# Conv layer's layer-norm: mean, squares and reciprocal deviation moved into PSUM banks, with the background modulation schedule and the split-engine choice adjusted

A Trainium2 kernel in Tile, reviewed for correctness before it was run.

## The reference

~~~python
import jax, jax.numpy as jnp
from jax import lax
import numpy as np
D_MODEL = 2048
BATCH = 1
SEQ = 256
DEPTH = 4
GRID_W = 64
CTX_LEN = 256
N_MIXERS = 3
D_BRANCH = D_MODEL
NORM_EPS = 1e-6
FOURIER_GROUPS = 8
HEAD_DIM = 64
N_HEADS = D_BRANCH // HEAD_DIM
N_KV_HEADS = 4
GQA_GROUP = N_HEADS // N_KV_HEADS
WINDOW = 128
BLOCK = 128
BAND = 3 * BLOCK
ROPE_BASE = 10000.0
ATTN_SCALE = HEAD_DIM ** -0.5
NEG_INF = -1e30
ATTN_IN = (N_HEADS + 2 * N_KV_HEADS) * HEAD_DIM + D_BRANCH
CONV_WIDTH = 31
N_FOURIER_LAYERS = (DEPTH + 2) // 3
N_ATTN_LAYERS = (DEPTH + 1) // 3
N_CONV_LAYERS = DEPTH // 3
kernel_name = 'hybrid_fourier_window_conformer_dit'
def rms_norm(x, g):
    xf = x.astype(jnp.float32)
    y = xf * lax.rsqrt(jnp.mean(xf * xf, axis=-1, keepdims=True) + NORM_EPS)
    return (y * g.astype(jnp.float32)).astype(x.dtype)
def layer_norm(x, g, b):
    xf = x.astype(jnp.float32)
    mu = jnp.mean(xf, axis=-1, keepdims=True)
    var = jnp.mean(jnp.square(xf - mu), axis=-1, keepdims=True)
    y = (xf - mu) * lax.rsqrt(var + NORM_EPS) * g.astype(jnp.float32) + b.astype(jnp.float32)
    return y.astype(x.dtype)
def ada_modulation(cond, w, b):
    m = jax.nn.silu(cond) @ w + b
    return jnp.split(m, 3, axis=-1)
def axial_rope_tables(n_tokens):
    rows = n_tokens // GRID_W
    row = jnp.repeat(jnp.arange(rows), GRID_W).astype(jnp.float32)
    col = jnp.tile(jnp.arange(GRID_W), rows).astype(jnp.float32)
    quarter = HEAD_DIM // 4
    inv_freq = ROPE_BASE ** (-jnp.arange(quarter, dtype=jnp.float32) / quarter)
    ang_r = row[:, None] * inv_freq[None, :]
    ang_c = col[:, None] * inv_freq[None, :]
    ang = jnp.concatenate([ang_r, ang_r, ang_c, ang_c], axis=-1)
    return jnp.cos(ang), jnp.sin(ang)
def apply_rope(x, cos, sin):
    n = x.shape[1]
    bshape = (1, n) + (1,) * (x.ndim - 3) + (HEAD_DIM,)
    xf = x.astype(jnp.float32)
    xr = xf.reshape(x.shape[:-1] + (2, 2, HEAD_DIM // 4))
    rot = jnp.stack([-xr[..., 1, :], xr[..., 0, :]], axis=-2).reshape(x.shape)
    return (xf * cos.reshape(bshape) + rot * sin.reshape(bshape)).astype(x.dtype)
def fourier_mix(h, w_in, w_out):
    b, n, _ = h.shape
    u, z = jnp.split(h @ w_in, 2, axis=-1)
    ug = u.reshape(b, n, FOURIER_GROUPS, D_BRANCH // FOURIER_GROUPS).astype(jnp.float32)
    mixed = jnp.fft.fft2(ug, axes=(1, 3), norm='ortho').real
    y = mixed.reshape(b, n, D_BRANCH).astype(h.dtype) * jax.nn.silu(z)
    return y @ w_out
def conformer_conv_mix(h, w_in, dw_w, dw_b, ln_g, ln_b, w_out):
    a, a_gate, z = jnp.split(h @ w_in, 3, axis=-1)
    g = a * jax.nn.sigmoid(a_gate)
    pad = CONV_WIDTH // 2
    y = lax.conv_general_dilated(
        g, dw_w[:, None, :].astype(g.dtype), window_strides=(1,),
        padding=[(pad, pad)], dimension_numbers=('NWC', 'WIO', 'NWC'),
        feature_group_count=D_BRANCH) + dw_b
    y = jax.nn.silu(layer_norm(y, ln_g, ln_b))
    return (y * jax.nn.silu(z)) @ w_out
def split_qkvz(h, w_in):
    b, n, _ = h.shape
    proj = h @ w_in
    q_end = N_HEADS * HEAD_DIM
    k_end = q_end + N_KV_HEADS * HEAD_DIM
    v_end = k_end + N_KV_HEADS * HEAD_DIM
    q = proj[..., :q_end].reshape(b, n, N_KV_HEADS, GQA_GROUP, HEAD_DIM)
    k = proj[..., q_end:k_end].reshape(b, n, N_KV_HEADS, HEAD_DIM)
    v = proj[..., k_end:v_end].reshape(b, n, N_KV_HEADS, HEAD_DIM)
    z = proj[..., v_end:]
    return q, k, v, z
def sink_softmax(s, sink):
    s_sink = jnp.broadcast_to(sink[None, :, :, None, None], s.shape[:-1] + (1,))
    p = jax.nn.softmax(jnp.concatenate([s, s_sink], axis=-1), axis=-1)
    return p[..., :-1]
def window_attention_mix(h, hc, w_in, sink, w_out, cos, sin, with_ctx_out):
    b, n, _ = h.shape
    n_ctx = hc.shape[1]
    n_blocks = n // BLOCK
    q, k, v, z = split_qkvz(h, w_in)
    qc, kc, vc, zc = split_qkvz(hc, w_in)
    q = apply_rope(q, cos, sin) * ATTN_SCALE
    k = apply_rope(k, cos, sin)
    sink = sink.reshape(N_KV_HEADS, GQA_GROUP).astype(jnp.float32)
    pad = ((0, 0), (BLOCK, BLOCK), (0, 0), (0, 0))
    kp = jnp.pad(k, pad)
    vp = jnp.pad(v, pad)
    q_off = jnp.arange(BLOCK)[:, None]
    k_off = jnp.arange(BAND)[None, :] - BLOCK
    rel_ok = jnp.abs(q_off - k_off) <= WINDOW
    def block(bi):
        start = bi * BLOCK
        qb = lax.dynamic_slice_in_dim(q, start, BLOCK, axis=1)
        kb = lax.dynamic_slice_in_dim(kp, start, BAND, axis=1)
        vb = lax.dynamic_slice_in_dim(vp, start, BAND, axis=1)
        kpos = start + k_off
        valid = rel_ok & (kpos >= 0) & (kpos < n)
        s_loc = jnp.einsum('bqhgd,bkhd->bhgqk', qb, kb).astype(jnp.float32)
        s_loc = jnp.where(valid, s_loc, NEG_INF)
        s_ctx = jnp.einsum('bqhgd,bkhd->bhgqk', qb, kc).astype(jnp.float32)
        p = sink_softmax(jnp.concatenate([s_loc, s_ctx], axis=-1), sink).astype(v.dtype)
        return (jnp.einsum('bhgqk,bkhd->bqhgd', p[..., :BAND], vb)
                + jnp.einsum('bhgqk,bkhd->bqhgd', p[..., BAND:], vc))
    o = lax.map(block, jnp.arange(n_blocks))
    o = jnp.moveaxis(o, 0, 1).reshape(b, n, D_BRANCH)
    out = (o * jax.nn.silu(z)) @ w_out
    if not with_ctx_out:
        return out, None
    s_c = jnp.einsum('bqhgd,bkhd->bhgqk', qc * ATTN_SCALE, kc).astype(jnp.float32)
    p_c = sink_softmax(s_c, sink).astype(vc.dtype)
    oc = jnp.einsum('bhgqk,bkhd->bqhgd', p_c, vc).reshape(b, n_ctx, D_BRANCH)
    out_c = (oc * jax.nn.silu(zc)) @ w_out
    return out, out_c
def setup_inputs(seed: int = 0) -> dict:
    key = jax.random.key(seed)
    ks = jax.random.split(key, 20)
    f32 = jnp.float32
    def nrm(k, shape, s):
        return jax.random.normal(k, shape, f32) * s
    d, e = D_MODEL, D_BRANCH
    return {
        'x': nrm(ks[0], (BATCH, SEQ, d), 1.0),
        'c': nrm(ks[1], (BATCH, d), 1.0),
        'ctx': nrm(ks[2], (BATCH, CTX_LEN, d), 1.0),
        'c_ctx': nrm(ks[3], (d,), 1.0),
        'norm_g': 1.0 + nrm(ks[4], (DEPTH, d), 0.05),
        'ada_w': nrm(ks[5], (DEPTH, d, 3 * d), 0.5 * d ** -0.5),
        'ada_b': nrm(ks[6], (DEPTH, 3 * d), 0.02),
        'four_w_in': nrm(ks[7], (N_FOURIER_LAYERS, d, 2 * e), d ** -0.5),
        'four_w_out': nrm(ks[8], (N_FOURIER_LAYERS, e, d), e ** -0.5),
        'attn_w_in': nrm(ks[9], (N_ATTN_LAYERS, d, ATTN_IN), d ** -0.5),
        'attn_sink': nrm(ks[10], (N_ATTN_LAYERS, N_HEADS), 0.5),
        'attn_w_out': nrm(ks[11], (N_ATTN_LAYERS, e, d), e ** -0.5),
        'conv_w_in': nrm(ks[12], (N_CONV_LAYERS, d, 3 * e), d ** -0.5),
        'conv_dw_w': nrm(ks[13], (N_CONV_LAYERS, CONV_WIDTH, e), CONV_WIDTH ** -0.5),
        'conv_dw_b': nrm(ks[14], (N_CONV_LAYERS, e), 0.02),
        'conv_ln_g': 1.0 + nrm(ks[15], (N_CONV_LAYERS, e), 0.05),
        'conv_ln_b': nrm(ks[16], (N_CONV_LAYERS, e), 0.02),
        'conv_w_out': nrm(ks[17], (N_CONV_LAYERS, e, d), e ** -0.5),
        'final_g': 1.0 + nrm(ks[18], (d,), 0.05),
    }
def reference(x, c, ctx, c_ctx, norm_g, ada_w, ada_b, four_w_in, four_w_out,
              attn_w_in, attn_sink, attn_w_out, conv_w_in, conv_dw_w, conv_dw_b,
              conv_ln_g, conv_ln_b, conv_w_out, final_g):
    n_tokens = x.shape[1]
    cos, sin = axial_rope_tables(n_tokens)
    for i in range(DEPTH):
        kind, j = i % N_MIXERS, i // N_MIXERS
        with_ctx = i < DEPTH - 1
        shift, scale, gate = ada_modulation(c, ada_w[i], ada_b[i])
        h = rms_norm(x, norm_g[i]) * (1.0 + scale[:, None, :]) + shift[:, None, :]
        shift_c, scale_c, gate_c = ada_modulation(c_ctx, ada_w[i], ada_b[i])
        hc = rms_norm(ctx, norm_g[i]) * (1.0 + scale_c) + shift_c
        if kind == 0:
            o = fourier_mix(h, four_w_in[j], four_w_out[j])
            oc = fourier_mix(hc, four_w_in[j], four_w_out[j]) if with_ctx else None
        elif kind == 1:
            o, oc = window_attention_mix(h, hc, attn_w_in[j], attn_sink[j], attn_w_out[j],
                                         cos, sin, with_ctx)
        else:
            conv_args = (conv_w_in[j], conv_dw_w[j], conv_dw_b[j], conv_ln_g[j],
                         conv_ln_b[j], conv_w_out[j])
            o = conformer_conv_mix(h, *conv_args)
            oc = conformer_conv_mix(hc, *conv_args) if with_ctx else None
        x = x + gate[:, None, :] * o
        if with_ctx:
            ctx = ctx + gate_c * oc
    return rms_norm(x, final_g)
_drawn_inputs = setup_inputs
def setup_inputs(seed=0):
    import zlib
    import numpy as np
    out = dict(_drawn_inputs(seed))
    spreads = {}
    factors = {'ctx': 4.026,
     'norm_g': 3.09,
     'ada_b': 2.86,
     'attn_sink': 64.0,
     'conv_dw_b': 8.0,
     'conv_ln_g': 7.604,
     'conv_ln_b': 25.312}
    for name, (base, spread) in spreads.items():
        noise = np.random.default_rng([zlib.crc32(name.encode()), seed]).standard_normal(out[name].shape)
        drawn = base * np.exp(spread * noise) if base else spread * noise
        out[name] = __import__('jax').numpy.asarray(drawn.astype(out[name].dtype))
    for name, factor in factors.items():
        out[name] = (out[name] * factor).astype(out[name].dtype)
    return out
~~~

## The kernel before

This version passed the check below.

Parts that the change does not touch are left out, as marked.

~~~python
import math
from contextlib import ExitStack
import numpy as np
import concourse.bass as bass
import concourse.tile as tile
from concourse import mybir
from concourse.masks import make_identity
from concourse._compat import with_exitstack
F32 = mybir.dt.float32
F32R = mybir.dt.float32r
BF16 = mybir.dt.bfloat16
AF = mybir.ActivationFunctionType
ALU = mybir.AluOpType
AX = mybir.AxisListType
PSUM = bass.MemoryType.PSUM
P = 128
D = 2048
KT = D // P
EPS = 1e-6
TAPS = 31
PAD = TAPS // 2
SPLIT_PRIO = 300
A0U = 7.5
T0U = 6.5
T0O = 9
T1 = 14.25
T1O = 17.5
T2 = 20.25
T2Z = 21
T2O = 21
SA = 22
SV = 26
SV1 = 28
SV2 = 26
LASTK = 1
WI = 5
OWN = 1
BS = 3
BS3 = 0
JZ = 8
A0Z = 2
PB1 = 0
PB1O = 0
PB2 = 0
CSP = 15
LSP = 0
MSP = 0
T0A = 1
LNW = 4
EV3 = 2
RP = 300
RP2 = 0
FH = 300
FJ = 3
FK = 0
NS1 = 2
TZ = 3
PB3 = 4
AWB = 4
RB = 4
TB = 3
CH = 300
HPK = 6
@with_exitstack
def dit_kernel(ctx: ExitStack, tc: tile.TileContext, x, c, ctxt, c_ctx, norm_g, ada_w, ada_b,
# ... lines 66 to 69 left out
    cp = ctx.enter_context(tc.tile_pool(name="cp", bufs=1))
    wp = ctx.enter_context(tc.tile_pool(name="wp", bufs=1))
    ps_rs = ctx.enter_context(tc.tile_pool(name="ps_rs", bufs=1, space=PSUM))
    def rs_bank(n="rsb"):
        return ps_rs.tile([P, 512], F32, tag="rs", name=nm(n))
    def pool(st, name, space=None):
        kw = {} if space is None else {"space": space}
        return st.enter_context(tc.tile_pool(name=name, bufs=1, reuse_waits="tile", **kw))
    uid = [0]
# ... lines 79 to 81 left out
    def tmp(shape=(P, 512), dt=F32):
        return wp.tile(list(shape), dt, tag="tmp", bufs=TB, name=nm("tmp"))
    ident = cp.tile([P, P], F32, name="ident")
    make_identity(nc, ident)
    ones = cp.tile([P, P], F32, name="ones")
    nc.vector.memset(ones[:], 1.0)
    eps_t = cp.tile([P, 1], F32, name="eps_t")
    nc.vector.memset(eps_t[:], EPS)
    sel = cp.tile([P, 2], F32, name="sel")
    for o in range(2):
        nc.vector.tensor_reduce(sel[:, o:o + 1], ident[:, o:o + 97:32], axis=AX.X, op=ALU.add)
    sel8 = cp.tile([P, 8], F32, name="sel8")
    nc.vector.tensor_copy(sel8[:].rearrange("p (g o) -> p g o", g=4),
                          ident[:].rearrange("p (g r) -> p g r", g=4)[:, :, 0:2])
    one0 = cp.tile([P, 32], F32, name="one0")
    nc.gpsimd.memset(one0[:], 0.0)
    nc.gpsimd.memset(one0[:, 0:1], 1.0)
    csil = cp.tile([P, KT, 2], F32, name="csil")
    csil0 = cp.tile([P, 4, 32], F32, name="csil0")
    nc.gpsimd.memset(csil0[:], 0.0)
    adabT = cp.tile([P, 192], F32, name="adabT")
    ngT = cp.tile([P, 64], F32, name="ngT")
    colT = cp.tile([P, 64], F32, name="colT")
    modc = [cp.tile([P, 48, 2 if l < 2 else 1], F32, name=f"modc{l}") for l in range(4)]
    def rows_T(dst, srcs, q=nc.scalar):
        n = sum(s.shape[0] for s in srcs)
        t = tmp((P, P))
        o = 0
        for s in srcs:
# ... lines 111 to 113 left out
        nc.tensor.transpose(pt[:, :n], t[:n, :], ident[:n, :n])
        if dst is not None:
            nc.vector.tensor_copy(dst, pt[:, :n])
        return pt
    def w_rows(w, k0, c0, n=2):
        return w[k0 * P:(k0 + n) * P, c0:c0 + 512].rearrange("(k p) c -> p k c", p=P)
    def w_pairs(w, g, c0):
# ... lines 121 to 123 left out
    def w_piece(src, deint=False, lo_eng=None, n=2, prio=SPLIT_PRIO):
        pl, nb = wbox[0], 2
        if wbox[3] is not None:
            wbox[4] += 1
            if wbox[4] % 3 == 1:
                pl, nb = wbox[3], 1
        raw = pl.tile([P, 2, 512], F32, tag="raw", bufs=nb, name=nm("raw"))
        if isinstance(src, list):
            for b, v in enumerate(src):
                nc.sync.dma_start(raw[:, :, b * 256:(b + 1) * 256], v)
        else:
            nc.sync.dma_start(raw[:, 0:n, :], src)
        pl, nb = wbox[0], 2
        if wbox[1] is not None:
            wbox[2] += 1
            if wbox[2] % 3 == 1:
                pl, nb = wbox[1], 1
        hi = pl.tile([P, 2, 512], F32R, tag="whi", bufs=nb, name=nm("whi"))
        lo = pl.tile([P, 2, 512], F32R, tag="wlo", bufs=nb, name=nm("wlo"))
# ... lines 143 to 146 left out
        else:
            iv, hv, lv = raw[:], hi[:], lo[:]
        eng = lo_eng or nc.vector
        if every[0] and lo_eng is None:
            every[1] += 1
            if every[1] % every[0] == 0:
                eng = nc.gpsimd
        with tc.high_priority(offset=prio):
            parts = n if eng is nc.vector else 1
            h = iv.shape[1] // parts
            for a in range(parts):
                c = slice(a * h, (a + 1) * h)
                nc.scalar.copy(hv[:, c], iv[:, c])
                eng.tensor_sub(lv[:, c], iv[:, c], hv[:, c].bitcast(F32))
        return hi, lo
    def gemm_T(outs, piece, rhs, kts, pump=None, span=(0, KT), n=2):
        for i, kt in enumerate(kts):
            whi, wlo = piece(kt)
            for ci, (o, first) in enumerate(outs):
                for k in range(n):
                    hh, hl = rhs(kt + k)
                    a, b = whi[:, k, ci * P:(ci + 1) * P], wlo[:, k, ci * P:(ci + 1) * P]
                    st = first and kt + k == span[0]
                    mm(o, a, hh, start=st, stop=False, skip_group_check=True)
                    mm(o, a, hl, start=False, stop=False, skip_group_check=True)
                    mm(o, b, hh, start=False, stop=kt + k == span[1] - 1, skip_group_check=True)
            if pump:
                pump()
    def outs4(banks):
        return [(b[:], True) for b in banks]
    def outs2(banks):
        return [(b[:, 256 * h:256 * h + 256], h == 0) for b in banks for h in range(2)]
    def gemm_N(accs, piece, lhs, kts, pump=None):
        for i, kt in enumerate(kts):
            whi, wlo = piece(kt)
            for m, acc in enumerate(accs):
                for k in range(2):
                    hh, hl = lhs(kt + k, m)
                    st = kt + k == 0
                    mm(acc[:], hh, whi[:, k, :], start=st, stop=False)
                    mm(acc[:], hh, wlo[:, k, :], start=False, stop=False)
                    mm(acc[:], hl, whi[:, k, :], start=False, stop=kt + k == KT - 1)
            if pump:
                pump()
    def ada_tiles(k, n, j, pl, pa):
        w = 2 * P * n
        for q in range(4):
            if j == 0 and q > 1:
                aw = wp.tile([P, D // 2], F32, tag="aw", bufs=AWB, name=nm("aw"))[:].rearrange("p (k c) -> p k c", k=4)
            else:
                aw = pl.tile([P, 4, 512], F32, tag="aw", bufs=2, name=nm("aw"))
# ... lines 198 to 207 left out
        with tc.high_priority(offset=FH if j < FJ else 0):
            a = tmp()
            nc.scalar.copy(a[:, :w], pa[:, :w])
            for i in range(2 * n):
                mm(pa[:, 2 * i:2 * i + 2], a[:, i * P:(i + 1) * P], sel[:], start=True, stop=True)
            for i, c0 in enumerate((16 + k, k)):
                dst = modc[0][:, c0:c0 + n, :]
                nc.vector.tensor_add(dst, pa[:, 2 * n * i:2 * n * (i + 1)].rearrange("p (k o) -> p k o", o=2),
                                     adabT[:, c0:c0 + n].unsqueeze(2).to_broadcast([P, n, 2]))
                if i == 0:
                    nc.vector.scalar_tensor_tensor(dst, dst, 1.0, ngT[:, k:k + n].unsqueeze(2).to_broadcast([P, n, 2]),
                                                   op0=ALU.add, op1=ALU.mult)
        yield
    def ada_group(l, s, st):
        pa = acc = None
        for kt in range(KT):
            aw = st.get(l, s, kt)
            if st.pe:
                fp = pa is None
                if fp:
                    pa = psa_box[0].tile([P, 512], F32, tag="ada", name=nm("pa"))
# ... lines 229 to 231 left out
                elif fp:
                    cs = wp.tile([P, 32], F32, name="cpad")[:]
# ... lines 234 to 238 left out
            else:
                cc = csil[:, kt, 0:1]
                fd = acc is None
                if fd:
                    acc = cp.tile([P, D], F32, tag="adacc", name=nm("adacc"))
                w = D // 2
                for i in range(2):
# ... lines 246 to 248 left out
                    else:
                        ins = nc.vector.scalar_tensor_tensor(acc[:, cs], aw[i][:], cc, acc[:, cs],
                                                             op0=ALU.mult, op1=ALU.add)
                    if ada_v.behind is not None:
                        tc.add_manual_dep(ins.ins, ada_v.behind.ins.name,
                                          mybir.DependencyInfo(mybir.DependencyClass.NoSync, mybir.DependencyReason.DATA),
                                          reason="the start of a layer goes first")
                        ada_v.behind = None
            yield
        no = 2 if acc is None else 1
        if acc is not None:
            fp = pa is None
            if fp:
                pa = rs_bank("pa")
            for g in range(4):
                mm(pa[32 * g:32 * g + 32, :], one0[:], acc[:, 512 * g:512 * g + 512],
                   start=fp, stop=True, skip_group_check=True)
        a = tmp()
        nc.scalar.copy(a[:], pa[:])
        for j in range(4):
            mm(pa[:, 8 * j:8 * j + 8], a[:, j * P:(j + 1) * P], sel8[:], start=True, stop=True, skip_group_check=True)
        no = min(no, 2 if l < 2 else 1)
        dst = modc[l][:, 16 * s:16 * s + 16, 0:no]
        c0 = 48 * l + 16 * s
        for o in range(no):
# ... lines 274 to 276 left out
        if s == 1:
            g = ngT[:, 16 * l:16 * l + 16].unsqueeze(2).to_broadcast([P, 16, no])
            nc.vector.scalar_tensor_tensor(dst, dst, 1.0, g, op0=ALU.add, op1=ALU.mult)
        yield
    psa_box = [None]
    class Stream:
        def __init__(self, pe, todo):
            self.todo, self.done, self.credit, self.pe = todo, 0, 0.0, pe
            self.open, self.it = False, self.run()
            self.behind = None
        def get(self, l, s, kt):
            aw = []
            for h in range(2):
                t = wp.tile([P, D // 2], F32, tag="aw", bufs=AWB, name=nm("aw"))
# ... lines 291 to 305 left out
        def close(self):
            if self.open:
                next(self.it)
                self.open = False
        def plan(self, quarters, steps):
            self.rate = max(0.0, (4 * quarters - self.done) / steps)
            self.goal = 4 * quarters
        def step(self):
            if self.done < self.goal:
                self.pump(self.rate)
            elif self.open:
                self.close()
        def until(self, l, s):
            need = KT * (self.todo.index((l, s)) + 1)
            self.credit = 0.0
            self.pump(max(0, need - self.done))
            if self.done == need:
                self.close()
    ada_a = Stream(True, [(0, 2), (1, 0), (1, 1)])
    ada_v = Stream(False, [(1, 2)] + [(l, s) for l in (2, 3) for s in range(3)])
    def shift(l, kt, o):
        return modc[l][:, kt, o:o + 1]
    def scale(l, kt, o):
        return modc[l][:, 16 + kt, o:o + 1]
    def gate(l, kt, o):
        return modc[l][:, 32 + kt, o:o + 1]
    def rstd_bc(sc, tag="ss", first=None):
        r = wp.tile([P, 4], F32, tag="rcol", bufs=2, name=nm("rcol"))
        nc.scalar.activation(r[:, :2], sc, AF.Sqrt, bias=eps_t[:], scale=1.0 / D)
        nc.vector.reciprocal(r[:, :2], r[:, :2])
        dg = tmp()
        nc.vector.tensor_scalar(dg[:, :P], ident[:], r[:, 0:1], None, op0=ALU.mult)
        nc.scalar.mul(dg[:, P:2 * P], ident[:], r[:, 1:2])
        pt = rs_bank("prs")
        mm(pt[:, :256], ones[:], dg[:, :256], start=True, stop=True)
        if first:
            first(pt[:, :256])
        rs = cp.tile([P, 256], F32, tag=tag, name=nm("rstd"))
        nc.scalar.copy(rs[:], pt[:, :256])
        return rs
    class Stats:
        def __init__(self, tag="ss", eng=None):
            self.k, self.tag, self.eng = 0, tag, eng or nc.vector
            self.ss = cp.tile([P, 256], F32, tag=tag, name=nm("ss"))
            self.last = []
        def add(self, src):
            dst = self.ss if self.k == 0 else tmp()
            nc.scalar.square(dst[:, :256], src)
            if self.k >= KT - LASTK:
                self.last.append(dst)
            elif self.k:
                self.eng.tensor_add(self.ss[:], self.ss[:], dst[:, :256])
            self.k += 1
            if self.k == KT - LASTK:
                self.pt = rs_bank("pss")
                self.col(self.ss)
            elif self.k > KT - LASTK:
                self.col(dst)
        def col(self, t):
            for m in range(2):
                mm(self.pt[:, m:m + 1], t[:, m * P:(m + 1) * P], ones[:, 0:1],
                   start=self.k == KT - LASTK and m == 0, stop=self.k == KT, skip_group_check=True)
        def cols(self):
            return self.pt
        def rstd(self, first=None):
            return rstd_bc(self.cols()[:, 0:2], self.tag, first)
    def sqrt_table(s):
        t = wp.tile([P, 4], F32, tag="rcol", bufs=2, name=nm("warm"))
        nc.scalar.activation(t[:, 0:1], s, AF.Sqrt)
    built = [None]
    def build_h(xt, rs, l, kt, o, hh, hl):
        t = tmp()
        n = xt.shape[-1]
        nc.vector.scalar_tensor_tensor(t[:, :n], xt, scale(l, kt, o), rs, op0=ALU.mult, op1=ALU.mult)
        nc.scalar.activation(hh, t[:, :n], AF.Identity, bias=shift(l, kt, o), scale=1.0)
        built[0] = nc.vector.scalar_tensor_tensor(hl, t[:, :n], shift(l, kt, o), hh.bitcast(F32),
                                                  op0=ALU.add, op1=ALU.subtract)
    hx = [None] * KT
    def new_hx(kt):
        hx[kt] = hxp.tile([P, 2, 256], F32R, tag=f"hx{kt}", name=nm("hx"))
        return hx[kt][:, 0, :], hx[kt][:, 1, :]
    def boundary(st, l, hold=False):
        def build(kt, rs):
            build_h(xT[kt][:], rs, l, kt, 0, *new_hx(kt))
        def first(prs):
            build(0, prs)
            build(1, prs)
        with tc.high_priority(offset=CH):
            rs = st.rstd(first)
            for kt in range(2, HPK):
                build(kt, rs[:])
# ... lines 397 to 399 left out
        for kt in range(HPK, KT):
            build(kt, rs[:])
    def split(hh, hl, src):
        nc.scalar.copy(hh, src)
        nc.vector.tensor_sub(hl, src, hh.bitcast(F32))
    xT = [cp.tile([P, 256], F32, name=f"xT{k}") for k in range(KT)]
    def load_dft(pl):
        raw = tmp()
        raw2 = tmp()
        hi = pl.tile([P, 896], F32R, name=nm("dfth"))
        lo = pl.tile([P, 896], F32R, name=nm("dftl"))
# ... lines 411 to 414 left out
    def fourier_u(accs, tabs, wk, psd, ys, w, dtag):
# ... lines 416 to 418 left out
        u2 = [wk.tile([P, 512], F32, tag=f"u{m}", name=nm("u")) for m in range(len(accs) - 2)]
        for t, b in zip(u2, accs[2:]):
            nc.scalar.copy(t[:], b[:])
        for s in range(w // 256):
            if s:
                us = split_r(u2)
            bs = [psd.tile([P, 512], F32, tag=dtag, bufs=2, name=nm("pb")) for _ in range(2)]
            for g in range(2):
                yield
                for p in range(2):
                    cs = slice(g * 256 + p * P, g * 256 + p * P + P)
                    o = bs[p][:, 256 * g:256 * g + 256]
                    for m, (uh, ul) in enumerate(us):
                        mm(o, uh[:, cs], tm[0][m], start=m == 0, stop=False)
                        mm(o, uh[:, cs], tm[1][m], start=False, stop=False)
                        mm(o, ul[:, cs], tm[0][m], start=False, stop=m == 1)
            t2 = tmp()
            nc.scalar.copy(t2[:], bs[1][:])
            b = [tmp(), tmp()]
            for t, op in zip(b, (ALU.add, ALU.subtract)):
                with tc.high_priority(offset=RP2):
                    nc.vector.tensor_tensor(t[:].rearrange("p (k e g) -> p g e k", e=2, g=2),
# ... lines 441 to 443 left out
            for e, (bh, bl) in enumerate(bsp):
                if e:
                    yield
                pm = psd.tile([P, 512], F32, tag=dtag, bufs=2, name=nm("pm"))
                for q, ks in enumerate((slice(0, 258), slice(258, 512))):
                    tq = slice(e * 256 + q * P, e * 256 + q * P + P)
                    mm(pm[:, ks], th[:, tq], bh[:, ks], start=True, stop=False)
                    mm(pm[:, ks], th[:, tq], bl[:, ks], start=False, stop=False)
                    mm(pm[:, ks], tl[:, tq], bh[:, ks], start=False, stop=True)
                t3, t4 = tmp(), tmp()
                nc.scalar.copy(t3[:, :254], pm[:, 258:])
                nc.vector.tensor_add(t4[:, :254], pm[:, 2:256], t3[:, :254])
# ... lines 456 to 462 left out
    def split_r(ts, own=True):
        out = []
        for i, t in enumerate(ts):
            h, o = [rbox[0].tile([P, 512], F32R, tag="r", bufs=RB, name=nm("r")) if own or not i
                    else tmp(dt=F32R) for _ in range(2)]
            with tc.high_priority(offset=RP):
                split(h[:], o[:], t[:])
# ... lines 470 to 488 left out
    hxp = ctx.enter_context(tc.tile_pool(name="hxp", bufs=1, reuse_waits="tile"))
# ... lines 490 to 493 left out
    cT = [pc_.tile([P, 2, 256], F32, tag=f"cT{k}", name=f"cT{k}") for k in range(8)]
# ... lines 495 to 499 left out
    aw0 = pool(stp, "aw0")
    psD = pool(l0, "psD0", PSUM)
    psa_box[0] = pool(l0, "psada0", PSUM)
    psA = pool(l0, "psA0", PSUM)
    pcs = rows_T(None, [c.rearrange("o (k p) -> (o k) p", p=P),
# ... lines 505 to 508 left out
    def ada_start(j):
        return ada_tiles(*steps[j], j, aw0, psa_box[0].tile([P, 512], F32, tag="ada", name=nm("pa")))
    nat = [[], []]
    ssn = wp.tile([P, 16], F32, name="ssn")
    ssc = wp.tile([P, 4], F32, name="ssc")
    def load_nat(s, src, w, tags):
        for q in range(D // w):
            for m in range(2):
                t = hp.tile([P, w], F32, tag=tags[2 * q + m], name=nm("nat"))
                nc.sync.dma_start(t[:], src[0, m * P:(m + 1) * P, q * w:(q + 1) * w])
                nat[s].append(t)
    def to_channels(s, w):
        for i, t in enumerate(nat[s]):
# ... lines 522 to 528 left out
            if m:
                for kk in range(w // 256):
                    pt = psA.tile([P, 512], F32, tag="acc", bufs=4, name=nm("pxt"))
# ... lines 532 to 543 left out
        with tc.high_priority(offset=CH):
            nc.vector.tensor_reduce(ssc[:, 2 * s:2 * s + 2], ssn[:, 8 * s:8 * s + 8]
                                    .rearrange("p (b q) -> p b q", q=4), axis=AX.X, op=ALU.add)
            return rstd_bc(ssc[:, 2 * s:2 * s + 2], "ssc" if s else "ss")
    sq = [hxp.tile([P, 512], F32, tag=f"hx{8 + i}", name=nm("sq")) for i in range(8)]
# ... lines 549 to 560 left out
    h0 = [(hxp.tile([P, 512], F32R, tag=f"hx{k}", name=nm("hh")),
           hp.tile([P, 512], F32R, tag=f"hl{k}", name=nm("hl"))) for k in range(KT)]
    ys = [hp.tile([P, 2, 512], F32, tag=f"y{g}", name=f"y0_{g}") for g in range(8)]
# ... lines 564 to 573 left out
    for o in range(2):
# ... lines 575 to 579 left out
        for cg in range(4):
            if cg % 2:
                next(nxt)
            banks = [psA.tile([P, 512], F32, tag="acc", bufs=4, name=nm("accz")) for _ in range(2)]
# ... lines 584 to 599 left out
    for j, (k0, n) in enumerate(steps):
# ... lines 601 to 603 left out
        for cg in range(4):
# ... lines 605 to 608 left out
            accs = [psA.tile([P, 512], F32, tag="acc", bufs=4, name=nm("accz")) for _ in range(4)]
# ... lines 610 to 631 left out
    def split_y0(kt):
        yh[kt] = (hxp.tile([P, 512], F32R, tag=f"hx{kt}", name=nm("yh")),
                  hp.tile([P, 512], F32R, tag=f"hl{kt}", name=nm("yl")))
# ... lines 635 to 643 left out
    for cg in range(4):
        accs = [psA.tile([P, 512], F32, tag="acc", bufs=4, name=nm("accu")) for _ in range(4)]
# ... lines 646 to 671 left out
    for cg in range(4):
        accs = [psA.tile([P, 512], F32, tag="acc", bufs=4, name=nm("acco")) for _ in range(4)]
# ... lines 674 to 699 left out
    hc = [hp.tile([P, 2, 2, 256], F32R, tag=f"hc{k}", name=f"hc{k}") for k in range(8)]
# ... lines 701 to 706 left out
    ropet = wk.tile([P, 2, 2, 2, 64], F32, name="ropet")
# ... lines 708 to 710 left out
    maskb = wk.tile([P, 2, P], BF16, name="maskb")
    nc.vector.tensor_copy(maskb[:], mraw[:, :256].rearrange("p (m k) -> p m k", m=2))
    identb = wk.tile([P, P], BF16, name="identb")
    nc.vector.tensor_copy(identb[:], ident[:])
    sk1 = wk.tile([1, 32], F32, name="sk1")
    nc.scalar.dma_start(sk1[:], attn_sink)
    def do_rope(dst, src, heads, m, which):
        cosb = ropet[:, m, which, 0, :].unsqueeze(1).to_broadcast([P, heads, 64])
        sv = ropet[:, m, which, 1, :].rearrange("p (a b i) -> p a b i", a=2, b=2)
# ... lines 720 to 736 left out
    def accA(n):
        return psA.tile([P, 512], F32, tag="acc", bufs=3, name=nm(n))
    def psT(n):
        return psS.tile([P, 512], F32, tag="t", name=nm(n))
    def psSS(n):
        return psS.tile([P, 512], F32, tag="s", bufs=2, name=nm(n))
    nsink = wk.tile([P, 32], F32, name="nsink")
    kTh = [wk.tile([P, 512], F32R, name=f"kTh{g}") for g in range(4)]
    kTl = [wk.tile([P, 512], F32R, name=f"kTl{g}") for g in range(4)]
    vt = [wk.tile([P, 256], F32, tag=f"v{m}", name=f"v{m}") for m in range(4)]
    def do_q(g):
# ... lines 748 to 750 left out
        for m in range(2):
# ... lines 752 to 754 left out
            t = wk.tile([P, 8, 2, 64], F32R, tag="qs", bufs=2, name=nm("qs"))
# ... lines 756 to 758 left out
        for i in range(4):
# ... lines 760 to 765 left out
            t = wk.tile([P, 512], F32R, tag="qT", bufs=4, name=nm("qT"))
# ... lines 767 to 769 left out
    def do_kv():
# ... lines 771 to 775 left out
        accs = [accA("acckv"), psSS("acckv"), psSS("acckv"), psS.tile([P, 512], F32, tag="o", name="acckv")]
        gemm_N(accs, lambda kt: w_piece(w_rows(wi, kt, D)), lhs1, range(0, KT, 2))
        for m in range(4):
# ... lines 779 to 785 left out
            kd = wk.tile([P, 2, 4, 2, 64], F32R, tag="qs", bufs=2, name=nm("kd"))
# ... lines 787 to 800 left out
    def do_attn(g, qT):
        es, nmx, rsum = [], [], []
        for m in range(2):
            nmx.append(wk.tile([P, 8], F32, tag="nmx", bufs=4, name=nm("nmx")))
            rsum.append(wk.tile([P, 8], F32, tag="rsum", bufs=4, name=nm("rsum")))
        for i in range(4):
            pTs = []
            for h in (2 * i, 2 * i + 1):
                pT = hp.tile([P, 4, 2, P], F32, tag=f"hc{npt[0] % 8}", name=nm("pT"))
                npt[0] += 1
                pTs.append(pT)
                for m in range(2):
                    s = psSS("s")
                    q = qT[i][:, (h % 2) * 256 + m * P:(h % 2) * 256 + (m + 1) * P]
                    mm(s[:], q, kTh[g][:], start=True, stop=False)
                    mm(s[:, (1 - m) * P:(2 - m) * P], identb[:], maskb[:, m, :], start=False, stop=False,
                       skip_group_check=True)
                    mm(s[:], q, kTl[g][:], start=False, stop=True)
                    nx = nmx[m][:, h:h + 1]
                    nc.vector.tensor_reduce(nx, s[:], axis=AX.X, op=ALU.max, negate=True)
                    nc.vector.tensor_tensor(nx, nx, nsink[:, 8 * g + h:8 * g + h + 1], op=ALU.min)
                    pe = wk.tile([P, 512], F32, tag="pe", bufs=2, name=nm("pe"))
# ... lines 823 to 828 left out
            po = psS.tile([P, 512], F32, tag="o", name=nm("po"))
# ... lines 830 to 835 left out
            for m in range(2):
                e = wk.tile([P, 2], F32, tag="es", bufs=4, name=nm("es"))
# ... lines 838 to 841 left out
                eb = wk.tile([P, 2, 64], F32, tag="eb", bufs=2, name=nm("eb"))
# ... lines 843 to 845 left out
            rb = wk.tile([P, 256], F32, tag="rb", bufs=2, name=nm("rb"))
            nc.scalar.copy(rb[:], po[:, 256:])
            j = 4 * g + i
            if j % 2 == 0:
                on[j // 2] = pc_.tile([P, 2, 256], F32, tag=f"cT{j // 2}", name=nm("on"))
# ... lines 851 to 860 left out
    for g in range(4):
        accs = [accA("accz") for _ in range(2)]
        gemm_T(outs2(accs), lambda kt: w_piece(w_rows(wi, kt, 2560 + g * 512)), rhsx, range(0, KT, 2), pump1)
        for i in range(2):
            sz = tmp()
            nc.scalar.activation(sz[:], accs[i][:], AF.Silu)
            o = on[2 * g + i]
            nc.vector.tensor_mul(o[:], o[:], sz[:].rearrange("p (k n) -> p k n", k=2))
            t = hp.tile([P, 2, 2, 256], F32R, tag=f"hc{2 * g + i}", name=nm("yh1"))
# ... lines 870 to 873 left out
    psA = pool(xs, "psA2", PSUM)
    psa_box[0] = pool(xs, "psada2", PSUM)
    def acc2(s, n=2):
        return [psA.tile([P, 512], F32, tag="acc", bufs=4, name=nm(s)) for _ in range(n)]
    def out_proj(l, piece, rhs, pmp, after):
        st = Stats()
        for cg in range(4):
            if cg == 3:
                sqrt_table(st.ss[:, 0:1])
                bk = acc2("acco", 3)
                outs = [(bk[0][:, :256], True), (bk[0][:, 256:], False), (bk[1][:, :256], True), (bk[2][:, :256], True)]
            else:
                outs = outs2(acc2("acco"))
            gemm_T(outs, lambda kt: piece(kt, cg), rhs, range(0, KT, 2), pmp)
            for ci in range(4):
                kt = 4 * cg + ci
                nc.vector.scalar_tensor_tensor(xT[kt][:], outs[ci][0], gate(l, kt, 0), xT[kt][:],
                                               op0=ALU.mult, op1=ALU.add)
                st.add(xT[kt][:])
                if after:
                    after(kt)
        return st
    ada_v.until(1, 2)
    ada_v.plan(T1O, SV1)
    if not PB1O:
        every[0] = 0
    st = out_proj(1, lambda kt, cg: w_piece(w_rows(attn_w_out[0], kt, cg * 512)),
                  lambda kt: (yh[kt // 2][:, 0, kt % 2, :], yh[kt // 2][:, 1, kt % 2, :]), pump1, None)
    ada_v.until(2, 1)
    list(boundary(st, 2))
# ... lines 904 to 909 left out
    wk = pool(l2, "wk2")
    psD = pool(l2, "psD2", PSUM)
    wi = conv_w_in[0]
    NP = 256 + 2 * PAD
    gp = [wk.tile([P, NP], F32, tag=f"gp{i}", name=f"gp{i}") for i in range(4)]
    for t in gp:
        nc.gpsimd.memset(t[:], 0.0)
    cv = [wk.tile([P, 256], F32, tag=f"cv{k}", name=f"cv{k}") for k in range(KT)]
    csum = wk.tile([P, 256], F32, name="csum")
    dwT = wk.tile([P, KT, 32], F32, name="dwT")
    def load_dw():
        for i in range(4):
            t = tmp((TAPS, 512))
            nc.scalar.dma_start(t[:TAPS, :], conv_dw_w[0, :, i * 512:(i + 1) * 512])
            pt = psD.tile([P, 512], F32, tag="cv", bufs=2, name=nm("pdw"))
# ... lines 925 to 928 left out
    cnt = [0]
    def lo_eng():
        cnt[0] += 1
        return nc.vector if cnt[0] <= PB2 else nc.gpsimd
    ada_v.pe = True
    ada_v.plan(T2, 64)
    pump2 = ada_v.step
    def piece_ga(kt, cg):
        return w_piece([wi[kt * P:(kt + 2) * P, c0:c0 + 256].rearrange("(k p) c -> p k c", p=P)
                        for c0 in (cg * 256, D + cg * 256)], lo_eng=lo_eng())
    for cg in range(8):
        accs = acc2("accg")
        sa = wk.tile([P, 512], F32, tag="sa", bufs=2, name=nm("sa"))
        sg = wk.tile([P, 512], F32, tag="sg", bufs=2, name=nm("sg"))
        gemm_T(outs2(accs), lambda kt: piece_ga(kt, cg), rhsx, range(0, KT, 2), pump2)
        if cg == 0:
            load_dw()
        nc.scalar.copy(sa[:], accs[0][:])
        nc.scalar.activation(sg[:], accs[1][:], AF.Sigmoid)
        for ci in range(2):
            kt = 2 * cg + ci
            gt = gp[kt % 4]
            nc.gpsimd.tensor_mul(gt[:, PAD:PAD + 256], sa[:, 256 * ci:256 * ci + 256], sg[:, 256 * ci:256 * ci + 256])
            pv = psD.tile([P, 512], F32, tag="cv", bufs=2, name=nm("pv"))
            if T0A:
                nc.scalar.activation(pv[:, :256], gt[:, 0:256], AF.Identity, bias=colT[:, kt:kt + 1],
                                     scale=dwT[:, kt, 0:1])
            else:
                nc.vector.tensor_scalar(pv[:, :256], gt[:, 0:256], dwT[:, kt, 0:1], colT[:, kt:kt + 1],
                                    op0=ALU.mult, op1=ALU.add)
            for t in range(1, TAPS):
                nc.vector.scalar_tensor_tensor(pv[:, :256], gt[:, t:t + 256], dwT[:, kt, t:t + 1], pv[:, :256],
                                               op0=ALU.mult, op1=ALU.add)
            nc.scalar.copy(cv[kt][:], pv[:, :256])
            if kt == 0:
                nc.vector.tensor_copy(csum[:], pv[:, :256])
            elif CSP > kt:
                nc.gpsimd.tensor_add(csum[:], cv[kt][:], csum[:])
            else:
                nc.vector.tensor_add(csum[:], pv[:, :256], csum[:])
    def ln_part():
        for _ in range(LNW):
            yield
        pmean = psD.tile([P, 512], F32, tag="cv", bufs=2, name="pmean")
        mm(pmean[:, :256], ones[:], csum[:], start=True, stop=True)
        mean = wk.tile([P, 256], F32, name="mean")
        nc.scalar.mul(mean[:], pmean[:, :256], 1.0 / D)
        st2 = Stats(eng=nc.gpsimd if LSP else None)
        yield
        for kt in range(KT):
            (nc.gpsimd if kt < MSP else nc.vector).tensor_sub(cv[kt][:], cv[kt][:], mean[:])
            st2.add(cv[kt][:])
            if kt % 3 == 2:
                yield
        rs2 = st2.rstd()
        yield
        for kt in range(KT):
            while kt >= len(zall):
                yield
            nc.vector.tensor_mul(cv[kt][:], cv[kt][:], rs2[:])
            nc.scalar.activation(cv[kt][:], cv[kt][:], AF.Silu, bias=colT[:, 32 + kt:33 + kt],
                                 scale=colT[:, 16 + kt:17 + kt])
            nc.vector.tensor_mul(cv[kt][:], cv[kt][:], zall[kt])
            split(yh[kt][:, 0, :], yh[kt][:, 1, :], cv[kt][:])
            if kt % 2:
                yield
    ada_v.pe = False
    ada_v.plan(T2Z, 32)
    yh = [hp.tile([P, 2, 256], F32R, tag=f"yh{k}", name=f"yh2_{k}") for k in range(KT)]
    zall = []
    def pump2z():
        between.step()
        pump2()
    LNP = 0
    for cg in range(4):
        accs = acc2("accz")
        gemm_T(outs2(accs), lambda kt: w_piece(w_rows(wi, kt, 2 * D + cg * 512), lo_eng=lo_eng()), rhsx,
               range(0, KT, 2), pump2z)
        for i in range(2):
            zt = wk.tile([P, 512], F32, tag="zt", bufs=8, name=nm("zt"))
            nc.scalar.activation(zt[:], accs[i][:], AF.Silu)
            zall += [zt[:, :256], zt[:, 256:]]
        if cg == LNP:
            between.put(ln_part())
    between.finish()
    ada_v.plan(T2O, SV2)
    st = out_proj(2, lambda kt, cg: w_piece(w_rows(conv_w_out[0], kt, cg * 512)),
                  lambda kt: (yh[kt][:, 0, :], yh[kt][:, 1, :]), pump2, None)
    ada_v.until(3, 1)
    list(boundary(st, 3))
    l2.close()
    l3 = ExitStack()
    hp = pool(l3, "h3")
    wk = pool(l3, "wk3")
    psD = pool(l3, "psD3", PSUM)
    tabs = load_dft(wk)
    wi = four_w_in[1]
    ys = [hp.tile([P, 2, 256], F32, tag=f"y{g}", name=f"y3_{g}") for g in range(8)]
    yh = [hp.tile([P, 2, 256], F32R, tag=f"yh{k}", name=f"yh3_{k}") for k in range(KT)]
    ada_v.plan(28, 60)
    rbox[0] = wk
    def pump5():
        if EV3 == 0 or between.n % 2 == EV3 - 1:
            between.step()
        else:
# ... lines 1034 to 1039 left out
    for cg in range(4):
        accs = acc2("accz")
        gemm_T(outs2(accs), lambda kt: w_piece(w_rows(wi, kt, D + cg * 512), deint=True,
                                                   lo_eng=nc.gpsimd if cg == 0 and kt < 2 * PB3 else None),
               rhsx, range(0, KT, 2), pump5)
        if cg:
# ... lines 1046 to 1048 left out
        accs = acc2("accu")
        gemm_N(accs, lambda kt: w_piece(w_rows(wi, kt, cg * 512)),
               lambda kt, m: (hx[kt][:, 0, m * P:(m + 1) * P], hx[kt][:, 1, m * P:(m + 1) * P]),
               range(0, KT, 2), ada_v.step)
        between.put(fourier_u(accs, tabs, wk, psD, ys[2 * cg:2 * cg + 2], 256, "cv"))
    ada_v.until(3, 2)
    cnt3 = [0]
# ... lines 1056 to 1060 left out
    onat = [[wk.tile([P, 512], F32, name=f"on{m}_{q}") for q in range(4)] for m in range(2)]
    xg = {}
    def fin(kt):
        t = wk.tile([P, 256], F32, tag="xg", bufs=5, name=nm("xg"))
        nc.scalar.mul(t[:], xT[kt][:], colT[:, 48 + kt:49 + kt])
        xg[kt] = t
        if kt % 4 == 3:
            for m in range(2):
                pt = psD.tile([P, 512], F32, tag="cv", bufs=2, name=nm("pfin"))
                for k in range(4):
                    nc.tensor.transpose(pt[:, k * P:(k + 1) * P], xg[kt - 3 + k][:, m * P:(m + 1) * P], ident[:])
                nc.vector.tensor_copy(onat[m][kt // 4][:], pt[:])
    st = out_proj(3, lambda kt, cg: w_piece(w_pairs(four_w_out[1], kt // 2, cg * 512)),
                  lambda kt: (yh[kt][:, 0, :], yh[kt][:, 1, :]), pump6, fin)
    rf = wk.tile([P, 2], F32, name="rf")
    nc.scalar.activation(rf[:], st.cols()[:, 0:2], AF.Sqrt, bias=eps_t[:], scale=1.0 / D)
    nc.vector.reciprocal(rf[:], rf[:])
    for q in range(4):
# ... lines 1079 to 1092 left out
def _rope():
# ... lines 1094 to 1100 left out
    sgn = np.tile(np.repeat(np.array([-1.0, 1.0], np.float32), 16), 2)[None, :]
# ... lines 1102 to 1111 left out
_INS = ['x', 'c', 'ctx', 'c_ctx', 'norm_g', 'ada_w', 'ada_b', 'four_w_in', 'four_w_out', 'attn_w_in',
        'attn_sink', 'attn_w_out', 'conv_w_in', 'conv_dw_w', 'conv_dw_b', 'conv_ln_g', 'conv_ln_b',
        'conv_w_out', 'final_g']
_OUTS = [((1, 256, 2048), 'float32')]
def kernel(**inputs):
    import concourse.bacc as _bacc
    from concourse.bass_utils import run_bass_kernel_spmd as _run
    nc = _bacc.Bacc("TRN2", target_bir_lowering=False, num_devices=1)
    arrays, args = {}, []
    data = {n: np.ascontiguousarray(inputs[n]) for n in _INS}
    data.update(dft=_dft(), rope=_rope(), maskc=_mask())
    for name, a in data.items():
        arrays[f"in_{name}_dram"] = a
        args.append(nc.dram_tensor(f"in_{name}_dram", a.shape, mybir.dt.from_np(a.dtype), kind="ExternalInput").ap())
    for i, (shape, dtype) in enumerate(_OUTS):
        dt = mybir.dt.from_np(np.dtype(dtype))
        args.append(nc.dram_tensor(f"out_{i}_dram", shape, dt, kind="ExternalOutput").ap())
# ... lines 1129 to 1134 left out
~~~

## The change

The conv layer's layer-norm now reads its per-token mean and reciprocal deviation straight from PSUM. It also writes its squares to two PSUM banks used in turn, instead of copying results to SBUF and taking scratch tiles. This removes copies, frees `tmp` slots and puts ScalarE's writes where they are quicker. The streamed modulation work is moved earlier (`T1O`, `T2`), so that none of it falls in the z projection beside the layer-norm. Half of the z weight splits go back to the default engine.

~~~diff
--- before.py
+++ after.py
@@ -23,10 +23,10 @@
 A0U = 7.5
 T0U = 6.5
 T0O = 9
 T1 = 14.25
-T1O = 17.5
-T2 = 20.25
+T1O = 18.25
+T2 = 21
 T2Z = 21
 T2O = 21
 SA = 22
 SV = 26
@@ -42,10 +42,8 @@
 PB1 = 0
 PB1O = 0
 PB2 = 0
 CSP = 15
-LSP = 0
-MSP = 0
 T0A = 1
 LNW = 4
 EV3 = 2
 RP = 300
@@ -328,17 +326,19 @@
     def scale(l, kt, o):
         return modc[l][:, 16 + kt, o:o + 1]
     def gate(l, kt, o):
         return modc[l][:, 32 + kt, o:o + 1]
-    def rstd_bc(sc, tag="ss", first=None):
+    def rstd_bc(sc, tag="ss", first=None, keep=False):
         r = wp.tile([P, 4], F32, tag="rcol", bufs=2, name=nm("rcol"))
         nc.scalar.activation(r[:, :2], sc, AF.Sqrt, bias=eps_t[:], scale=1.0 / D)
         nc.vector.reciprocal(r[:, :2], r[:, :2])
         dg = tmp()
         nc.vector.tensor_scalar(dg[:, :P], ident[:], r[:, 0:1], None, op0=ALU.mult)
         nc.scalar.mul(dg[:, P:2 * P], ident[:], r[:, 1:2])
         pt = rs_bank("prs")
         mm(pt[:, :256], ones[:], dg[:, :256], start=True, stop=True)
+        if keep:
+            return pt[:, :256]
         if first:
             first(pt[:, :256])
         rs = cp.tile([P, 256], F32, tag=tag, name=nm("rstd"))
         nc.scalar.copy(rs[:], pt[:, :256])
@@ -347,10 +347,12 @@
         def __init__(self, tag="ss", eng=None):
             self.k, self.tag, self.eng = 0, tag, eng or nc.vector
             self.ss = cp.tile([P, 256], F32, tag=tag, name=nm("ss"))
             self.last = []
-        def add(self, src):
-            dst = self.ss if self.k == 0 else tmp()
+        def add(self, src, out=None):
+            if self.k == 0 or self.k >= KT - LASTK:
+                out = None
+            dst = self.ss if self.k == 0 else tmp() if out is None else out
             nc.scalar.square(dst[:, :256], src)
             if self.k >= KT - LASTK:
                 self.last.append(dst)
             elif self.k:
@@ -366,10 +368,10 @@
                 mm(self.pt[:, m:m + 1], t[:, m * P:(m + 1) * P], ones[:, 0:1],
                    start=self.k == KT - LASTK and m == 0, stop=self.k == KT, skip_group_check=True)
         def cols(self):
             return self.pt
-        def rstd(self, first=None):
-            return rstd_bc(self.cols()[:, 0:2], self.tag, first)
+        def rstd(self, first=None, keep=False):
+            return rstd_bc(self.cols()[:, 0:2], self.tag, first, keep)
     def sqrt_table(s):
         t = wp.tile([P, 4], F32, tag="rcol", bufs=2, name=nm("warm"))
         nc.scalar.activation(t[:, 0:1], s, AF.Sqrt)
     built = [None]
@@ -970,23 +972,24 @@
         for _ in range(LNW):
             yield
         pmean = psD.tile([P, 512], F32, tag="cv", bufs=2, name="pmean")
         mm(pmean[:, :256], ones[:], csum[:], start=True, stop=True)
-        mean = wk.tile([P, 256], F32, name="mean")
-        nc.scalar.mul(mean[:], pmean[:, :256], 1.0 / D)
-        st2 = Stats(eng=nc.gpsimd if LSP else None)
+        nc.scalar.mul(pmean[:, :256], pmean[:, :256], 1.0 / D)
+        psq = [psD.tile([P, 512], F32, tag="cv", bufs=2, name="psq0"),
+               psa_box[0].tile([P, 512], F32, tag="ada", name="psq1")]
+        st2 = Stats()
         yield
         for kt in range(KT):
-            (nc.gpsimd if kt < MSP else nc.vector).tensor_sub(cv[kt][:], cv[kt][:], mean[:])
-            st2.add(cv[kt][:])
+            nc.vector.tensor_sub(cv[kt][:], cv[kt][:], pmean[:, :256])
+            st2.add(cv[kt][:], psq[kt % 2][:, :256])
             if kt % 3 == 2:
                 yield
-        rs2 = st2.rstd()
+        rs2 = st2.rstd(keep=True)
         yield
         for kt in range(KT):
             while kt >= len(zall):
                 yield
-            nc.vector.tensor_mul(cv[kt][:], cv[kt][:], rs2[:])
+            nc.vector.tensor_mul(cv[kt][:], cv[kt][:], rs2)
             nc.scalar.activation(cv[kt][:], cv[kt][:], AF.Silu, bias=colT[:, 32 + kt:33 + kt],
                                  scale=colT[:, 16 + kt:17 + kt])
             nc.vector.tensor_mul(cv[kt][:], cv[kt][:], zall[kt])
             split(yh[kt][:, 0, :], yh[kt][:, 1, :], cv[kt][:])
@@ -1001,9 +1004,9 @@
         pump2()
     LNP = 0
     for cg in range(4):
         accs = acc2("accz")
-        gemm_T(outs2(accs), lambda kt: w_piece(w_rows(wi, kt, 2 * D + cg * 512), lo_eng=lo_eng()), rhsx,
+        gemm_T(outs2(accs), lambda kt: w_piece(w_rows(wi, kt, 2 * D + cg * 512), lo_eng=nc.gpsimd if cg < 2 else None), rhsx,
                range(0, KT, 2), pump2z)
         for i in range(2):
             zt = wk.tile([P, 512], F32, tag="zt", bufs=8, name=nm("zt"))
             nc.scalar.activation(zt[:], accs[i][:], AF.Silu)
~~~

## The check

The check is the build for the chip, then a run in the instruction-level simulator with its race detector on. The run must end, and the outputs must be finite and agree with the reference within bounds. The ways it can end:

A. it passes
B. a data race: two accesses to the same memory (SBUF, PSUM or DRAM) that nothing orders, a PSUM bank conflict among them
C. a semaphore race: a wait that different increments can meet, or an increment or clear that is not ordered with a wait and can change what the wait sees
D. deadlock or hang: instructions wait on each other for ever, whether the build finds the cycle, the simulator stops, or the run times out
E. NaN or inf turns up in an output or on the way
F. wrong values: finite, but they differ from the reference by more than the check allows
G. a read of memory that was never written or still holds another tile's data, or an access out of bounds
H. the build refuses the kernel: no space, an operand or instruction that the hardware rules do not allow, or a check of the builder such as low-precision accumulation
I. the chip stops the program with an error

## The review, before the run

**PSUM budget in the conv layer.** The banks are `rs` 1, `acc` 4, `cv` 2 and `ada` 1, which makes 8. No new bank is added, so each new tile must take its turn in an existing tag.

**`cv` tag (2 slots).** `pmean` and `psq0` follow the last `pv` tiles. Nothing later in the layer takes `cv`, and neither tile waits for the other's release. Safe.

**`rs` tag (1 slot).** `pss` is last read by the Sqrt in `rstd_bc`, before `prs` is first written. With `keep=True`, `prs` stays live until the last `tensor_mul(cv[kt][:], cv[kt][:], rs2)`. The next user is out_proj's `pss`, which comes after `between.finish()`. No ada group closes in the z phase. Safe.

**`ada` tag (1 slot), the place that deserves the least trust.** `psq1` is `psa_box[0].tile([P, 512], F32, tag="ada", name="psq1")`. The other user is `pa` in `ada_group`, which lives from its group's first PE step to the group's close.

Counts, with 16 steps per group:
- `until` needs `KT * (index + 1)` and `plan` sets `goal = 4 * quarters`.
- `T1O = 18.25` gives goal 73, which is step 9 of group 4, (3,0).
- `ada_v.pe = True` and `plan(T2, 64)` then give goal 84 at a rate of 11/64. The g/a loop makes 8 × 8 = 64 pumps, so `done` reaches 84.
- Group 4 ends at 80. Group 5, (3,1), therefore runs its steps 0 to 3 on the PE and takes the `ada` bank for a new `pa`.
- `pe` becomes False. `T2Z = 21` and `T2O = 21` both give goal 84, so the stream stands still through the z phase and out_proj(2).
- Group 5 resumes only at `ada_v.until(3, 1)`, after out_proj(2). It then runs 12 VectorE steps, the `one0` matmuls into `pa`, `a = tmp()`, `nc.scalar.copy(a[:], pa[:])` and the `sel8` matmuls.

So `pa` is first written before `psq1`, and its last accesses come long after `psq1` in the code. The square for kt = 1 is `psq1`'s first write, and it must wait until `pa` is released.

Reordering could save this only if group 5's close were independent of the layer-norm. The aw loads, `adacc` and the VectorE steps are independent. `a = tmp()` is not, because tiles of tag `tmp` are first written in code order. Ahead of `a` stand `dg` in `st2.rstd(keep=True)` and the 15 scratch squares of out_proj(2). `dg` needs the reciprocal of the full statistics, which include the kt = 1 square in `psq1`.

The cycle is: `psq1` waits for `pa`'s release, `pa` waits for `a`, `a` waits for `dg`, and `dg` waits for `psq1`. No line closes it. The old version also held `pa` open here (goal 81, group 5 at one step), but nothing else wanted the bank. The new `T2` does not end on a group boundary, which would be 80.

**Operands.** `tensor_sub` with `pmean`, `tensor_add` of a square to `ss`, and `tensor_mul` with `rs2` each take one PSUM input, as the Trainium skill's PSUM page requires for VectorE. The PSUM writes are fp32 by ScalarE. GpSimd does not touch this path; `Stats()` defaults to VectorE. Safe.

**Uninitialised reads.** The squares write `[:, :256]` and the adds read the same range. `pmean` is scaled in place over the range the matmul wrote. Safe.

**Stats logic.** `out` is dropped for k = 0 and for the last tile, so `ss` and `self.last` are as before. Other callers pass no `out`. Safe.

**Ordering and numerics.** The arithmetic is unchanged. `lo_eng=None` for cg ≥ 2 is an existing path. The new PE/VectorE division of the modulation sum is the same mixed form as before.

Chances: A 9%, B 1%, C 1%, D 84%, E 0.5%, F 1.5%, G 1%, H 2%, I 0%.

Forecast: D

## The result

The version deadlocked.

~~~text
DeadlockException: Deadlock detected!
Tile psq1_14395 (needed by I-14430, InstActivation from kernel.py::355) is waiting for a slot of tag 'ada' of pool 'psada2' (bufs=1); all of that tag's slots are held by pa_2221_13227.
Tile whi_2424_15286 (needed by I-15288, InstTensorCopy from kernel.py::157) is waiting for a slot of tag 'whi' of pool 'wB' (bufs=1); all of that tag's slots are held by whi_2415_15190.
Tile raw_2435_15412 (needed by I-15413, InstDMACopy from kernel.py::133) is waiting for a slot of tag 'raw' of pool 'wB' (bufs=1); all of that tag's slots are held by raw_2426_15316.
Tile whi_2427_15318 (needed by I-15320, InstTensorCopy from kernel.py::157) is waiting for a slot of tag 'whi' of pool 'wA' (bufs=2); all of that tag's slots are held by whi_2418_15222, whi_2421_15254.
Tile raw_2432_15380 (needed by I-15381, InstDMACopy from kernel.py::133) is waiting for a slot of tag 'raw' of pool 'wA' (bufs=2); all of that tag's slots are held by raw_2423_15284, raw_2429_15348.
Tile aw_2657_16923 (needed by I-16924, InstDMACopy from kernel.py::290) is waiting for a slot of tag 'aw' of pool 'wp' (bufs=4); all of that tag's slots are held by aw_2614_16630, aw_2629_16765, aw_2645_16855, aw_2656_16921.
If the tiles on a line above must be live at the same time, raise bufs= for their tag or give some of them another tag.
  line 1132, in kernel: with tile.TileContext(nc) as tc:
~~~

## The repair

A later version passed the same check. Against the failing version:

~~~diff
--- before.py
+++ after.py
@@ -968,25 +968,24 @@
                 nc.gpsimd.tensor_add(csum[:], cv[kt][:], csum[:])
             else:
                 nc.vector.tensor_add(csum[:], pv[:, :256], csum[:])
     def ln_part():
         for _ in range(LNW):
             yield
         pmean = psD.tile([P, 512], F32, tag="cv", bufs=2, name="pmean")
         mm(pmean[:, :256], ones[:], csum[:], start=True, stop=True)
         nc.scalar.mul(pmean[:, :256], pmean[:, :256], 1.0 / D)
-        psq = [psD.tile([P, 512], F32, tag="cv", bufs=2, name="psq0"),
-               psa_box[0].tile([P, 512], F32, tag="ada", name="psq1")]
+        psq = psD.tile([P, 512], F32, tag="cv", bufs=2, name="psq")
         st2 = Stats()
         yield
         for kt in range(KT):
             nc.vector.tensor_sub(cv[kt][:], cv[kt][:], pmean[:, :256])
-            st2.add(cv[kt][:], psq[kt % 2][:, :256])
+            st2.add(cv[kt][:], psq[:, 256 * (kt % 2):256 * (kt % 2) + 256])
             if kt % 3 == 2:
                 yield
         rs2 = st2.rstd(keep=True)
         yield
         for kt in range(KT):
             while kt >= len(zall):
                 yield
             nc.vector.tensor_mul(cv[kt][:], cv[kt][:], rs2)
             nc.scalar.activation(cv[kt][:], cv[kt][:], AF.Silu, bias=colT[:, 32 + kt:33 + kt],
~~~

## Which parts matter

Each of these was run through the same check:

- only the part of the repair at lines 977 to 978 (from `psq = [psD.tile([P, 512], F32, tag="cv", bufs=2, name="psq0"),`) of the failing version: was refused by the build ("IndexError: too many indices for AP: access pattern is 1-dimensional, but 2 were indexed /   line 172, in gemm_T: pump() /   line 1002, in pump2z: between.step()")

## Why

The fault is the second square buffer, `psa_box[0].tile([P, 512], F32, tag="ada", name="psq1")`. It asks for the one `ada` bank while an unfinished modulation group still holds it.

**Code order of holder and waiter.**

1. The holder comes first. Each group takes 16 steps. `T1O = 18.25` sets the goal to 73, and `T2 = 21` sets it to 84. The g/a loop has 8 × 8 = 64 pumps at a rate of 11/64, which is 11 steps. Group (3,0) covers steps 64 to 80, so (3,1) runs four steps with `ada_v.pe = True` and writes its `pa` in tag `ada`. `pump` itself is left out above, so this rests on the rate and goal lines.
2. `T2Z = 21` and `T2O = 21` repeat goal 84, so no step of (3,1) is issued in the z loop or in out_proj(2).
3. The waiter comes second, in `ln_part`. `Stats.add` drops `out` for kt = 0, so the square for kt = 1 is the first write of `psq1`. The message names an InstActivation at line 355, which by the hunk header is `nc.scalar.square(dst[:, :256], src)`.
4. The last accesses to `pa` come third, under `ada_v.until(3, 1)` after out_proj(2): the `one0` matmuls, `nc.scalar.copy(a[:], pa[:])`, the `sel8` matmuls and the `nc.vector.tensor_add` that reads `pa[:, :32]`.

**The cycle.** `psq1` waits for `pa` to be released, and `pa` waits for the close of its group. The close needs `a = tmp()`. Tiles of tag `tmp` are first written in code order, and `dg` of `st2.rstd(keep=True)` stands ahead of `a`. `dg` needs the full sum of squares, which includes the one in `psq1`. The first line of the message shows the first link: `psq1` waits, and `pa_2221_13227` holds the only slot.

**The repair.** It makes one `cv` tile and uses its halves in turn: `psq[:, 256 * (kt % 2):256 * (kt % 2) + 256]`. A bank holds 512 fp32, so both halves fit. `pmean` and `psq` fill the two `cv` slots, and `ln_part` no longer asks for `ada`. `pa` may then stay open through the layer-norm. This is a cure: the circular wait is gone, and no partial sum is disturbed. The two halves now share a bank, so a ScalarE square into one half and a VectorE add from the other can no longer overlap. The cost of that was not measured.

Both places of the repair belong together. With the tile line alone, the build stopped with an IndexError, because `psq[kt % 2][:, :256]` then indexes a single AP twice. That run shows the second place is needed. It does not test the slot question.

**Not the cause by themselves.** The new `T1O` and `T2`, the `keep` argument, the in-place scaling of `pmean` and the `lo_eng` change all remain in the version that passed. By the same count the old goal of 81 also opened (3,1) on the PE, yet that version passed, since nothing else wanted the bank.

**Not settled.** The message does not print the middle of the cycle and has no `tmp` line. The `tmp` link is derived from the code and the slot order. The `whi`, `raw` and `aw` lines fit work stalled behind the layer-norm, but no run separates them. A `T2` ending at 80 might also avoid this conflict; not run.

## On a chip

The build found the cycle, so no program reached a chip. Had such waits been emitted they would be an unsatisfiable set of dependencies, which the Trainium skill's "Debugging Trainium Hangs" page lists as a cause of kernel hangs. Had the slot been granted without waiting, the code shows that the square would overwrite columns 0 to 255 of the open partial sum in `pa`.

## The review in hindsight

The review forecast D and named the waiter, the holder and the bank that the message later printed. The deciding step was to count the background stream to a number: goal 84 against a group boundary at 80, so "Group 5, (3,1), therefore runs its steps 0 to 3 on the PE and takes the `ada` bank for a new `pa`".

The second step that mattered was to look for an escape by reordering before concluding. The review found the close of the group tied to the layer-norm through `a = tmp()` and `dg`. Without that link, the group might have been finished early and the bank released.

It also explained why the earlier version passed with `pa` open: nothing else wanted the bank. The message confirms the first link of the cycle and is silent on the `tmp` link, which remains a derivation.

## What to carry to other kernels

When a change borrows a one-slot PSUM tag from another part of the kernel, find every tile of that tag and place its first write and its last access in code order. A generator that accumulates in the background can hold its bank across phases in which it issues nothing, so count its steps against its group boundaries. Then check whether closing the holder needs anything ordered behind the waiter, shared scratch tags included.
